# A change to a kernel

A Trainium2 kernel in raw Bass. Each change is traced through the code before it is run; then its result is given, and at the end why.

## The inputs

From the reference program:

~~~python
D_MODEL = 1024
BATCH = 1
SEQ = 1024
DEPTH = 1
GRID_W = 64
CTX_LEN = 256
HEAD_DIM = 64
DIFF_HEADS = 4
DIFF_V_DIM = 2 * HEAD_DIM
GQA_HEADS = 8
GQA_KV_HEADS = 2
MIX_WIDTH = DIFF_HEADS * DIFF_V_DIM + GQA_HEADS * HEAD_DIM
IN_SIZES = (DIFF_HEADS * 2 * HEAD_DIM, DIFF_HEADS * 2 * HEAD_DIM, DIFF_HEADS * DIFF_V_DIM,
            GQA_HEADS * HEAD_DIM, GQA_KV_HEADS * HEAD_DIM, GQA_KV_HEADS * HEAD_DIM)
IN_WIDTH = sum(IN_SIZES)
ROPE_THETA = 10000.0
Q_BLOCK = 128
N_EXPERTS = 64
N_GROUPS = 8
TOPK_GROUPS = 4
TOP_K = 8
EXPERT_DIM = 256
SHARED_DIM = 256
ROUTED_SCALE = 2.5
EXPERT_BLOCK = 256
N_MOD = 6
EPS = 1e-6
kernel_name = "hybrid_diffattn_gqa_moe_dit_block"
_drawn_inputs = setup_inputs
def setup_inputs(seed: int = 0) -> dict:
    key = jax.random.key(seed)
    ks = jax.random.split(key, 32)
    f32 = jnp.float32
    def nrm(k, shape, scale):
        return jax.random.normal(k, shape, f32) * scale
    def gain(k, shape):
        return 1.0 + 0.1 * jax.random.normal(k, shape, f32)
    L, D = DEPTH, D_MODEL
    return {
        "x": nrm(ks[0], (BATCH, SEQ, D), 1.0),
        "c": nrm(ks[1], (BATCH, D), 1.0),
        "ctx": nrm(ks[2], (BATCH, CTX_LEN, D), 1.0),
        "c_ctx": nrm(ks[3], (D,), 1.0),
        "w_mod": nrm(ks[4], (L, D, N_MOD * D), D ** -0.5),
        "b_mod": nrm(ks[5], (L, N_MOD * D), 0.02),
        "g_pre_mix": gain(ks[6], (L, D)),
        "g_post_mix": gain(ks[7], (L, D)),
        "w_in": nrm(ks[8], (L, D, IN_WIDTH), D ** -0.5),
        "q_norm_g": gain(ks[9], (L, HEAD_DIM)),
        "k_norm_g": gain(ks[10], (L, HEAD_DIM)),
        "lambda_q1": nrm(ks[11], (L, HEAD_DIM), 0.1),
        "lambda_k1": nrm(ks[12], (L, HEAD_DIM), 0.1),
        "lambda_q2": nrm(ks[13], (L, HEAD_DIM), 0.1),
        "lambda_k2": nrm(ks[14], (L, HEAD_DIM), 0.1),
        "subln_g": gain(ks[15], (L, DIFF_V_DIM)),
        "w_out": nrm(ks[16], (L, MIX_WIDTH, D), MIX_WIDTH ** -0.5),
        "g_pre_ffn": gain(ks[17], (L, D)),
        "g_post_ffn": gain(ks[18], (L, D)),
        "w_router": nrm(ks[19], (L, D, N_EXPERTS), D ** -0.5),
        "router_bias": nrm(ks[20], (L, N_EXPERTS), 0.01),
        "w_exp_gate": nrm(ks[21], (L, N_EXPERTS, D, EXPERT_DIM), D ** -0.5),
        "w_exp_up": nrm(ks[22], (L, N_EXPERTS, D, EXPERT_DIM), D ** -0.5),
        "w_exp_down": nrm(ks[23], (L, N_EXPERTS, EXPERT_DIM, D), EXPERT_DIM ** -0.5),
        "w_sh_gate": nrm(ks[24], (L, D, SHARED_DIM), D ** -0.5),
        "w_sh_up": nrm(ks[25], (L, D, SHARED_DIM), D ** -0.5),
        "w_sh_down": nrm(ks[26], (L, SHARED_DIM, D), SHARED_DIM ** -0.5),
    }
def setup_inputs(seed=0):
    import zlib
    import numpy as np
    out = dict(_drawn_inputs(seed))
    spreads = {}
    factors = {}
    for name, (base, spread) in spreads.items():
        noise = np.random.default_rng([zlib.crc32(name.encode()), seed]).standard_normal(out[name].shape)
        drawn = base * np.exp(spread * noise) if base else spread * noise
        out[name] = __import__('jax').numpy.asarray(drawn.astype(out[name].dtype))
    for name, factor in factors.items():
        out[name] = (out[name] * factor).astype(out[name].dtype)
    return out
~~~

## The kernel

This version passes the check below. Parts that the changes do not touch are left out, as marked.

~~~python
import math
from contextlib import ExitStack
import numpy as np
import concourse.bass as bass
from concourse import mybir
F32 = mybir.dt.float32
F32R = mybir.dt.float32r
BF16 = mybir.dt.bfloat16
I32 = mybir.dt.int32
U32 = mybir.dt.uint32
ALU = mybir.AluOpType
ACT = mybir.ActivationFunctionType
AX = mybir.AxisListType
P = 128
D = 1024
KD = D // P
SEQ, CTX = 1024, 256
NT, NC = SEQ // P, CTX // P
# ... lines 19 to 28 left out
E, FE = 64, 256
# ... lines 30 to 37 left out
WS = 5
# ... lines 39 to 54 left out
def chain(eng, s, start=0):
    n = [0]
    def step(ins):
        n[0] += 1
        ins.then_inc(s, 1)
        eng.wait_ge(s, start + n[0])
# ... lines 61 to 63 left out
def front(b, a, ident, rows, nlam, mhalf, vv, q_d, k_d):
# ... lines 65 to 67 left out
    RAW, WR = 4, 10
# ... lines 69 to 81 left out
    XSLOT = {t: s for s, t in enumerate((2, 3, 4, 5, 6, 7))}
# ... lines 83 to 103 left out
    turn_no = {what: i for i, what in enumerate(turns)}
# ... lines 105 to 107 left out
    with ExitStack() as ph:
# ... lines 109 to 113 left out
        wH = b.sb(ph, "w_in_high", [P, WR, 512], F32R)
# ... lines 115 to 189 left out
        def _(pool):
# ... lines 191 to 199 left out
            for i, t in enumerate(XORDER):
# ... lines 201 to 206 left out
            for r, g in ((G1, "g_post_mix"), (A2, "g_pre_ffn"), (G2, "g_post_ffn")):
                pool.dma_start(rows[:, r], a[g].broadcast_to([P, D])).then_inc(s_gains, 16)
# ... lines 209 to 214 left out
        def _(sp):
# ... lines 216 to 232 left out
            def store(n):
# ... lines 234 to 238 left out
                for part, st in enumerate((sH, sL)):
                    if kind == "q":
                        sp.dma_start(q_d[part, h0:h0 + 2 * pairs, :, (t - NC) * P:(t - NC + 1) * P].rearrange("(j e) d n -> (e d) j n", e=2),
                                     st[:, u, 0:pairs].bitcast(F32)).then_inc(s_st[u], 16)
                    else:
                        for e in range(2):
                            sp.dma_start(k_d[h0 + e:h0 + 2 * pairs:2, part, :, t * P:(t + 1) * P].rearrange("j d n -> d j n"),
# ... lines 246 to 285 left out
        def _(act):
# ... lines 287 to 290 left out
            for j, v in enumerate(("lambda_q1", "lambda_k1", "lambda_q2", "lambda_k2")):
# ... lines 292 to 302 left out
            def w_high(c, k):
# ... lines 304 to 311 left out
                act.activation(wH[:, m % WR, 0:w], raw[:, m % RAW, 0:w], ACT.Copy).then_inc(s_wh, 1)
# ... lines 313 to 321 left out
            def turned_high(n):
# ... lines 323 to 328 left out
                act.activation(sH[:, j % 2, 0:pairs], psT[:, i % 2, 0:pairs * P].rearrange("p (j n) -> p j n", n=P), ACT.Copy,
                               scale=SCALE if kind == "q" else 1.0).then_inc(s_Th, 1)
            def out_chunk(n):
# ... lines 332 to 336 left out
                if kind == "v":
                    act.wait_ge(s_T, turn_no["h", 2, KD - 1] + 1)
                    act.activation(vv[:, t, 0:512], psC[:, n % 4], ACT.Copy).then_inc(s_che, 1)
# ... lines 340 to 343 left out
                if kind == "kv":
                    act.wait_ge(s_T, turn_no["h", 2, KD - 1] + 1)
                    act.activation(vv[:, t, 512:640], psC[:, n % 4, w:w + P], ACT.Copy)
                act.activation(qk[:, n % 2, 0:w], psC[:, n % 4, 0:w], ACT.Copy).then_inc(s_che, 1)
# ... lines 348 to 360 left out
            for n in range(NU + LAG):
# ... lines 362 to 380 left out
                if n in SPREADS and LATER[SPREADS[n]][0] == B2:
# ... lines 382 to 384 left out
                    act.activation(rows[:, r, half * MC:(half + 1) * MC], psB[:], ACT.Copy).then_inc(s_row, 1)
# ... lines 386 to 391 left out
        def _(dve):
# ... lines 393 to 399 left out
            nc.vector.tensor_tensor(silu[:].rearrange("p k c -> p c k"), sg[:], cs[:], ALU.mult).then_inc(s_silu, 1)
# ... lines 401 to 403 left out
            step(nc.vector.tensor_tensor(lamv[:, 0], lamv[:, 0], lamv[:, 1], ALU.mult))
            step(nc.vector.tensor_tensor(lamv[:, 2], lamv[:, 2], lamv[:, 3], ALU.mult))
# ... lines 406 to 425 left out
            def w_low(c, k):
                m, w = c * KD + k, CH[c][1]
                dve.wait_ge(s_wh, m + 1)
                nc.vector.tensor_tensor(wL[:, m % WR, 0:w], raw[:, m % RAW, 0:w], wH[:, m % WR, 0:w].bitcast(F32), ALU.subtract).then_inc(s_wl, 1)
            def h_low(g, k):
# ... lines 431 to 437 left out
                step(nc.vector.tensor_scalar(ht[:, 0:w], psT[:, i % 2, 0:w], mcol[:, who, 1, k:k + 1], mcol[:, who, 0, k:k + 1],
                                             ALU.mult, ALU.add))
                nc.vector.tensor_tensor(hL[:, k, at:at + w], ht[:, 0:w], hH[:, k, at:at + w].bitcast(F32), ALU.subtract).then_inc(s_Tl, 1)
            def turned_low(n):
# ... lines 442 to 445 left out
                nc.vector.scalar_tensor_tensor(sL[:, j % 2, 0:pairs], psT[:, i % 2, 0:pairs * P].rearrange("p (j n) -> p j n", n=P),
                                               SCALE if kind == "q" else 1.0, sH[:, j % 2, 0:pairs].bitcast(F32),
                                               ALU.mult, ALU.subtract).then_inc(s_Tl, 1)
            def head_squares(n):
# ... lines 450 to 454 left out
                step(nc.vector.scalar_tensor_tensor(J, X, 1.0 / HD, X, ALU.mult, ALU.mult))
                nc.vector.tensor_reduce(hss[:, n % 2, 0, 0:nh], J, AX.X, ALU.add).then_inc(s_hv, 1)
            def rotary(n):
# ... lines 458 to 466 left out
                if n in normed:
                    dve.wait_ge(s_rr, n_normed(n) + 1)
                    step(nc.vector.tensor_tensor(X, X, hss[:, n % 2, 1, 0:nh].unsqueeze(2).broadcast_to([P, nh, HD]), ALU.mult))
                    step(nc.vector.tensor_tensor(X, X, gain[:, int(kind == "kv")].unsqueeze(1).broadcast_to([P, nh, HD]), ALU.mult))
# ... lines 471 to 476 left out
                nc.vector.tensor_tensor(Y.rearrange("p (h d) -> p h d", d=HD), X, rt[:, t - NC, 0:1, :].broadcast_to([P, nh, HD]), ALU.mult)
# ... lines 478 to 480 left out
                for f in range(2):
                    for s_ in range(2):
                        ins = nc.vector.tensor_tensor(T5[:, f, :, s_], X5[:, f, :, 1 - s_], S5[:, f, s_:s_ + 1].broadcast_to([P, nh, 16]), ALU.mult)
# ... lines 484 to 494 left out
            nc.vector.scalar_tensor_tensor(mcol[:, :, 1], mcol[:, :, 1], 1.0,
                                           gcol[:].unsqueeze(1).broadcast_to([P, 2, KD]), ALU.add, ALU.mult).then_inc(s_cols, 1)
# ... lines 497 to 503 left out
            for n in range(NU + LAG):
# ... lines 505 to 528 left out
                if n in SPREADS and LATER[SPREADS[n]][0] != B2:
                    j = SPREADS[n]
                    r, half = LATER[j]
                    R = rows[:, r, half * MC:(half + 1) * MC]
                    dve.wait_ge(s_mt, EARLY + j + 1)
                    dve.wait_ge(s_gains, 48)
                    if r == A2:
                        nc.vector.scalar_tensor_tensor(R, psB[:], 1.0, R, ALU.add, ALU.mult).then_inc(s_row, 1)
                    else:
                        nc.vector.tensor_tensor(R, psB[:], R, ALU.mult).then_inc(s_row, 1)
        @block.tensor
        def _(pe):
# ... lines 541 to 546 left out
            def t_h(g, k):
# ... lines 548 to 552 left out
                for e, t in enumerate(tiles):
# ... lines 554 to 576 left out
            for n in range(NU + LAG):
                if n < NU:
# ... lines 579 to 583 left out
                    for k in range(KD):
# ... lines 585 to 589 left out
                        for i, (H, W) in enumerate(((hH, wH), (hL, wH), (hH, wL))):
# ... lines 591 to 614 left out
def attention(b, a, ident, rows, nlam, mhalf, moe, wa, vv, q_d, k_d, o_d, rows_d, slot_d, y2_d):
    nc = b.nc
    mask, total, before, ones, first_row, token = moe
# ... lines 618 to 659 left out
    with ExitStack() as ph:
# ... lines 661 to 705 left out
        S = psS[:].rearrange("p b n -> p (b n)")
# ... lines 707 to 709 left out
        def _(sp):
# ... lines 711 to 719 left out
            sp.dma_start(rows_d, rows[0:1].rearrange("p r n -> p (r n)")).then_inc(s_later, 16)
# ... lines 721 to 734 left out
        def wait_mixed(eng, u, i):
            if i in ON_POOL:
                eng.wait_ge(s_mixp, n_mixp[u] + mixes(u, True).index(i) + 1)
            else:
                eng.wait_ge(s_mixd, n_mixd[u] + mixes(u, False).index(i) + 1)
        @block.gpsimd
        def _(pool):
            def load_k(hd):
                pool.dma_start(k2[:, hd], k_d[hd].rearrange("e d n -> (e d) n")).then_inc(s_k[hd // 2], 16)
            def load_q(u):
# ... lines 745 to 748 left out
                for part, dst in enumerate((qh, ql)):
                    for r in range(2):
                        pool.dma_start(dst[r * HD:(r + 1) * HD, u % 2, 0:nh * w].rearrange("p (c n) -> p c n", n=w),
                                       q_d[part, h0:h0 + nh, :, at:at + w].rearrange("c d n -> d c n")).then_inc(s_q[u % 2], 16)
            def mix(u, i):
# ... lines 754 to 758 left out
                nc.gpsimd.tensor_scalar(B, B, cs[:, n % 4, 1:2], None, ALU.mult).then_inc(s_cs, 1)
# ... lines 760 to 785 left out
        def _(act):
# ... lines 787 to 805 left out
            def out_p(u, kt):
# ... lines 807 to 810 left out
                act.activation(pd[:, g % KEEP], pT(u, kt), ACT.Copy).then_inc(s_ev, 1)
            def out_o(u):
# ... lines 813 to 815 left out
                act.activation(oT[:], psO[:], ACT.Copy).then_inc(s_oT, 1)
# ... lines 817 to 831 left out
        def _(dve):
# ... lines 833 to 840 left out
            def second_scale(u, i):
# ... lines 842 to 846 left out
                nc.vector.scalar_tensor_tensor(cs[:, n % 4, 1:2], sm[:, u % 3, i, 0:1], nlam[:, 0:1], cs[:, n % 4, 0:1],
                                               ALU.mult, ALU.mult).then_inc(s_c, 1)
                if i not in ON_POOL:
                    dve.wait_ge(s_c, n + 1)
                    nc.vector.scalar_tensor_tensor(pr[:, u % 2, i], pb[:, i % 2], cs[:, n % 4, 1:2], pr[:, u % 2, i],
                                                   ALU.mult, ALU.add).then_inc(s_mixd, 1)
            def finish(u):
# ... lines 854 to 857 left out
                if units[u][0] == "d":
                    nc.vector.tensor_tensor(ow[:], psO[:].rearrange("p (t n) -> p t n", n=P),
                                            rs[:].unsqueeze(2).broadcast_to([P, 4, P]), ALU.mult).then_inc(s_of, 1)
                    dve.wait_ge(s_of, u + 1)
                    step(nc.vector.tensor_tensor(oq[:], ow[:], ow[:], ALU.mult))
                    step(nc.vector.tensor_reduce(ms[:, 0], oq[:], AX.X, ALU.add))
                    nc.vector.tensor_scalar(ms[:, 1], ms[:, 0], 1.0 / DIFF_V, EPS, ALU.mult, ALU.add).then_inc(s_ov, 1)
                else:
                    nc.vector.tensor_tensor(ob[:, u % 2, 0:256].rearrange("p (j d) -> p j d", d=HD),
                                            psO[:, 0:256].rearrange("p (j d) -> p j d", d=HD),
                                            rs[:].unsqueeze(2).broadcast_to([P, 4, HD]), ALU.mult).then_inc(s_of, 1)
                    dve.wait_ge(s_of, u + 1)
                    dve.sem_inc(s_o, 1)
            def finish_norm(u):
# ... lines 872 to 874 left out
                step(nc.vector.tensor_tensor(ow[:], ow[:], ms[:, 2].unsqueeze(2).broadcast_to([P, 4, P]), ALU.mult))
                nc.vector.tensor_tensor(ob[:, u % 2].rearrange("p (t n) -> p t n", n=P), ow[:],
                                        sg[:].unsqueeze(1).broadcast_to([P, 4, P]), ALU.mult).then_inc(s_o, 1)
# ... lines 878 to 905 left out
        def _(pe):
            def qk(u, r):
# ... lines 908 to 915 left out
                for at, w in ((0, 512), (512, 512), (1024, 256)) if base % 512 == 0 else ((256, 512), (768, 512), (0, 256)):
                    if w == 256 and n >= 1 and third_bank(*owner[n - 1]) == third_bank(u, r):
                        pe.wait_ge(s_e, n)
                    for part in (qh, ql):
                        last = nc.tensor.matmul(S[:, base + at:base + at + w], part[:, u % 2, cols], k2[:, kv_head(u, r), at:at + w],
                                                start=(part is qh), stop=(part is ql))
# ... lines 922 to 934 left out
            def pv(u, kt):
# ... lines 936 to 945 left out
                else:
                    for half, k in enumerate((kt - 1, kt)):
# ... lines 948 to 962 left out
            qk(1, 1)
            LAG = 3
            for u in range(NU):
                at = rows_at(u)
                for kt in range(KT_N):
                    tr(u, kt)
                    if kt == 1 and u >= 1:
                        back(u - 1)
                    if kt >= LAG:
                        pv(u, kt - LAG)
                    if kt in at:
                        qk(u + 1, at[kt])
                for kt in range(KT_N - LAG, KT_N):
                    if u + 2 < NU:
                        if kt == KT_N - LAG:
                            qk(u + 2, 0)
                        if kt == KT_N - 1:
                            qk(u + 2, 1)
                    pv(u, kt)
            back(NU - 1)
def place(pool, slot_d, p8, token, s_slots, t):
    for k in range(TOPK):
        pool.indirect_dma_start(slot_d, bass.IndirectOffsetOnAxis(ap=p8[:, t % 2, k:k + 1], axis=0), token[:, t:t + 1], None,
# ... lines 986 to 1000 stand in the diff
    NA = wa.shape[1]
    NM = (E - 1) // WS
    G = TABLE // P
    NS = KD // 2
    RING = 8
    K = 1024
    with ExitStack() as ph:
        wH = b.at("w_out_high", [P, KD, D], F32R, 16 * K)
        wL = b.at("w_out_low", [P, KD, D], F32R, 48 * K)
        wb = b.at("w_out_rest", [P, KD - NA, D], F32, 80 * K)
        ot = b.at("o_in", [P, D], F32, 128 * K)
        xr = b.at("x_in", [P, D], F32, 132 * K)
        oH = b.at("oT_high", [P, KD, P], F32R, 136 * K)
        oL = b.at("oT_low", [P, KD, P], F32R, 140 * K)
        x1 = b.at("x1_row", [P, D], F32, 144 * K)
        h2 = b.at("h2_row", [P, D], F32, 148 * K)
        w_g = b.at("w_shared_gu", [P, KD, 2 * FE], F32, 152 * K)
        w_d = b.at("w_shared_down", [P, 2, D], F32, 168 * K)
        hT = b.at("h2T", [P, 4, KD, P], F32, 176 * K)
        aT = b.at("act_T", [P, 2, P], F32, 192 * K)
        ga = b.at("gate_a", [P, FE], F32, 193 * K)
        gb = b.at("gate_b", [P, FE], F32, 194 * K)
        yb = b.at("y_shared", [P, D], F32, 195 * K)
# ... lines 1024 to 1033 left out
        part = b.at("block_numbers", [P, G], F32, small + 2048)
# ... lines 1035 to 1047 left out
        wt = [b.at(f"e_weight{u}", [P, 1], F32, misc + 160 + 32 * u) for u in range(2)]
        xH = b.at("gatheredT_high", [P, KD, P], F32R, 9 * K)
        tab = b.at("block_table", [1, 4, TABW], I32, 13 * K)
        eH = b.at("w_gate_up_high", [P, KD, 2 * FE], F32R, 16 * K)
        eL = b.at("w_gate_up_low", [P, KD, 2 * FE], F32R, 32 * K)
# ... lines 1053 to 1056 left out
        gae = b.at("e_gate_a", [P, FE], F32, 76 * K)
        gbe = b.at("e_gate_b", [P, FE], F32, 77 * K)
        aH = b.at("e_actT_high", [P, 2, P], F32R, 78 * K)
        aL = b.at("e_actT_low", [P, 2, P], F32R, 79 * K)
        ring = b.at("w_experts", [P, WS, 6144], F32, 80 * K)
        xtA = b.at("x1_tiles", [P, 6, D], F32, 176 * K)
        xtB = b.at("x1_tiles_last", [P, 2, D], F32, 80 * K)
        g2 = b.at("gain_row", [P, D], F32, 88 * K)
        yB = b.at("y_tiles_last", [P, 2, D], F32, 92 * K)
        yA = b.at("y_tiles", [P, 6, D], F32, 104 * K)
        yo = b.at("y_tiles_odd", [P, NT, D], F32, 128 * K)
        fj = b.at("f_square", [P, 2, D], BF16, 160 * K)
        fm = b.at("f_mean", [P, 3, NT], F32, 164 * K)
        psT = b.pb(ph, "ps_t", [P, 2, 512])
        psY = b.pb(ph, "ps_y", [P, 2, 512])
        psD = b.pb(ph, "ps_d", [P, 2, 512])
        psR = b.pb(ph, "ps_r", [P, 512])
        psG = b.pb(ph, "ps_g", [P, 512])
        S = {n: b.sem(ph, "r_" + n) for n in (
            "weights", "rest", "wH", "wL", "T", "Te", "oL", "proj", "sqP", "rs1", "x1", "sqX", "rs2", "h2", "logit", "expR", "gu",
            "silu", "act", "down", "yout", "routed", "rows", "dve", "pool")}
        s_o = b.sem(ph, "o_loaded")
        s_xr = b.sem(ph, "xr_loaded")
        s_x1s = b.sem(ph, "x1_stored")
        s_h2s = b.sem(ph, "h2_stored")
        s_ys = b.sem(ph, "y_stored")
        s_cst = b.sem(ph, "t_const")
        s_col = b.sem(ph, "t_cols")
        s_pe = b.sem(ph, "t_counts_then_rows")
        s_tab = b.sem(ph, "t_ready")
        X = {n: b.sem(ph, "e_" + n) for n in (
            "xT", "xH", "xL", "wH", "wL", "wused", "gu", "silu", "act", "aTp", "aH", "dh", "dl",
            "dn", "y", "weight", "rows", "target", "landed", "carry", "zeroed", "ended")}
        s_scat = [b.sem(ph, f"e_scattered{u}") for u in range(2)]
        s_gather = [b.sem(ph, f"e_gathered{u}") for u in range(2)]
        s_index = [b.sem(ph, f"e_index_loaded{u}") for u in range(2)]
        s_sum = b.sem(ph, "f_sum")
        s_sq = b.sem(ph, "f_sq")
        s_rs = b.sem(ph, "f_rs")
        s_out = b.sem(ph, "f_out")
        s_st = b.sem(ph, "f_stored")
        block = ph.enter_context(nc.Block())
        NW = 5
        LAST = NT + LAG + 1
        used = [(E - u + WS - 1) // WS * 48 for u in range(WS)]
        s_odd = [(s_o, NT * 16), (s_xr, NT * 16), (s_w[2], used[2]), (s_w[3], used[3])]
        turns = [("o", 0, 0), ("o", 0, 1)]
        for t in range(LAST + 1):
            if 1 <= t <= NT:
                turns += [("h", t - 1, 0), ("h", t - 1, 1)]
            if t + 1 < NT:
                turns += [("o", t + 1, 0), ("o", t + 1, 1)]
            if 0 <= t - 2 - LAG < NT:
                turns += [("a", t - 2 - LAG, 0)]
            if 2 <= t <= NT + 1:
                turns += [("r", t - 2, 0)]
        turn_no = {what: i for i, what in enumerate(turns)}
        copied = [w for w in turns if w[0] != "r"]
        copy_no = {what: i for i, what in enumerate(copied)}
# ... lines 1116 to 1120 left out
        def read(eng, c, at, hi):
            return eng.value_load(tab[0:1, c, ds(at, 1)], min_val=0, max_val=hi)
        def blocks(eng, body):
            count = eng.value_load(tab[0:1, 3, E:E + 1], min_val=1, max_val=NBLK // 2)
            with eng.Fori(0, count) as i:
# ... lines 1126 to 1133 left out
        def _(sp):
# ... lines 1135 to 1138 left out
            def landed(n):
                sp.wait_ge(s_w[n % WS], (n // WS + 1) * 48)
                sp.sem_inc(X["landed"], 1)
            def finished(n):
                done = read(sp, 3, n, NBLK)
                sp.wait_ge(X["dn"], done * 2 + 1)
# ... lines 1145 to 1149 left out
            sp.dma_start(w_g[:, :, 0:FE], a["w_sh_gate"][0].rearrange("(p k) n -> p k n", k=KD)).then_inc(S["weights"], 16)
            sp.dma_start(w_g[:, :, FE:], a["w_sh_up"][0].rearrange("(p k) n -> p k n", k=KD)).then_inc(S["weights"], 16)
# ... lines 1152 to 1154 left out
            for t in range(LAST + 1):
# ... lines 1156 to 1168 left out
                if t in AHEAD_OF:
                    if t == 1:
                        sp.wait_ge(S["wL"], len(CHUNKS))
                    load_expert(sp, a, ring, s_w, *AHEAD_OF[t])
                if t == NT:
                    sp.dma_start(part[:], a["k_part"]).then_inc(s_cst, 16)
                    sp.dma_start(step_row[:], a["k_steps"].broadcast_to([P, NM])).then_inc(s_cst, 16)
                    landed(0)
                    landed(1)
                if t == NT + 1:
# ... lines 1179 to 1181 left out
                    load_expert(sp, a, ring, s_w, 2)
                if 0 <= t - 2 - LAG < NT:
                    s = t - 2 - LAG
                    sp.wait_ge(S["yout"], 2 * s + 2)
                    sp.dma_start(y_d[0][s * P:(s + 1) * P, :], yb[:]).then_inc(s_ys, 16)
            landed(2)
            sp.wait_ge(s_ys, NT * 16)
            for n in range(3, WS):
                load_expert(sp, a, ring, s_w, n)
            landed(3)
            sp.wait_ge(s_tab, 1)
            for n in range(WS, E):
                finished(n - WS)
                load_expert(sp, a, ring, s_w, n)
                landed(n - 1)
            finished(E - WS)
            sp.dma_start(xtA[:], x1_d[0:6 * P, :].rearrange("(t p) n -> p t n", p=P)).then_inc(s_w[4], 16)
            landed(E - 1)
            finished(E - WS + 1)
            sp.dma_start(xtB[:], x1_d[6 * P:, :].rearrange("(t p) n -> p t n", p=P)).then_inc(s_w[0], 16)
            sp.dma_start(g2[:], rows_d[:, G2 * D:(G2 + 1) * D].broadcast_to([P, D])).then_inc(s_w[0], 16)
            finished(E - WS + 2)
            sp.wait_ge(X["ended"], 1)
            for h in range(3):
                sp.dma_start(yA[:, 2 * h:2 * h + 2], y_d[0][2 * h * P:(2 * h + 2) * P, :].rearrange("(t p) n -> p t n", p=P)).then_inc(s_w[1], 16)
            sp.dma_start(yB[:], y_d[0][6 * P:NT * P, :].rearrange("(t p) n -> p t n", p=P)).then_inc(s_w[1], 16)
            sp.wait_ge(X["ended"], 2)
            for h in range(4):
                sp.dma_start(yo[:, 2 * h:2 * h + 2], y_d[1][2 * h * P:(2 * h + 2) * P, :].rearrange("(t p) n -> p t n", p=P)).then_inc(s_odd[h][0], 16)
            for t in range(NT):
                sp.wait_ge(s_out, t + 1)
                sp.dma_start(out[0, t * P:(t + 1) * P, :], y_tile(t)).then_inc(s_st, 16)
            sp.wait_ge(s_st, NT * 16)
        @block.gpsimd
        def _(pool):
            def rstd1(t):
                m = ms[:, t % 2]
                pool.wait_ge(S["sqP"], 2 * t + 2)
                nc.gpsimd.tensor_tensor(m[:, 2:3], m[:, 0:1], m[:, 1:2], ALU.add).then_inc(S["pool"], 1)
                pool.wait_ge(S["pool"], 3 * t + 1)
                nc.gpsimd.tensor_tensor(m[:, 3:4], m[:, 2:3], mhalf[:, 16:17], ALU.add).then_inc(S["pool"], 1)
                pool.wait_ge(S["pool"], 3 * t + 2)
                nc.gpsimd.tensor_tensor(m[:, 4:5], m[:, 3:4], mhalf[:, 0:1], ALU.pow).then_inc(S["rs1"], 1)
            def rstd2(t):
                m = ms[:, t % 2]
                pool.wait_ge(S["sqX"], t + 1)
                nc.gpsimd.tensor_tensor(m[:, 6:7], m[:, 5:6], mhalf[:, 16:17], ALU.add).then_inc(S["pool"], 1)
                pool.wait_ge(S["pool"], 3 * t + 3)
                nc.gpsimd.tensor_tensor(m[:, 7:8], m[:, 6:7], mhalf[:, 0:1], ALU.pow).then_inc(S["rs2"], 1)
            def index(n, u):
                row = read(pool, 1, n, E * SEQ)
                pool.sem_inc(X["carry"], 1)
                pool.dma_start(ir[:, ds(n & (RING - 1), 1)], slot_d[ds(row, P), :]).then_inc(s_index[u], 16)
            def gather(n, turn, u, first=False):
                pool.wait_ge(s_index[u], turn * 16 + 16)
                if not first:
                    pool.wait_ge(X["xT"], n * 2 - 2)
                    pool.wait_ge(X["weight"], n - 1)
                pool.sem_inc(X["carry"], 1)
                nc.gpsimd.tensor_copy(gi[u][:], ir[:, ds(n & (RING - 1), 1)]).then_inc(X["rows"], 1)
                pool.wait_ge(X["rows"], n + 1)
                pool.sem_inc(X["carry"], 1)
                pool.indirect_dma_start(xg[u][:], None, h2_d, bass.IndirectOffsetOnAxis(ap=gi[u][:, 0:1], axis=0),
                                        bounds_check=SEQ - 1, oob_is_err=False).then_inc(s_gather[u], 16)
            def body(i, n, u):
# ... lines 1247 to 1249 left out
                pool.sem_inc(X["carry"], 1)
                nc.gpsimd.tensor_copy(si[u][:], ir[:, ds(n & (RING - 1), 1)]).then_inc(X["target"], 1)
                pool.wait_ge(X["target"], n + 1)
                pool.wait_ge(X["y"], n * 2 + 4)
                pool.sem_inc(X["carry"], 1)
                pool.indirect_dma_start(y_d[u], bass.IndirectOffsetOnAxis(ap=si[u][:, 0:1], axis=0), ye[u][:], None,
                                        bounds_check=SEQ + P - 1, compute_op=ALU.add).then_inc(s_scat[u], 16)
            for u in range(2):
                pool.dma_start(y_d[u][SEQ:SEQ + P, :], a["k_zeros"][0:P, :]).then_inc(s_scat[u], 16)
            for t in range(NT + 2):
                if t < NT:
                    rstd1(t)
                    rstd2(t)
                if t == NT:
                    pool.wait_ge(S["h2"], NT)
                    for what in xg:
                        nc.gpsimd.memset(what[:], 0.0).then_inc(X["zeroed"], 1)
                if t >= 2:
                    pool.wait_ge(S["rows"], t - 1)
                    place(pool, slot_d, p8, token, s_slots, t - 2)
            pool.wait_ge(s_tab, 1)
            for u in range(2):
                pool.wait_ge(s_slots[u], NT // 2 * TOPK * 16)
            index(0, 0)
            index(1, 1)
            pool.wait_ge(X["zeroed"], 2)
            pool.wait_ge(s_h2s, NT * 16)
# ... lines 1277 to 1289 stand in the diff
                pool.sem_inc(X["ended"], 1)
            for u in range(2):
                pool.wait_ge(s_gather[u], count * 16 + 32)
                pool.wait_ge(s_index[u], count * 16 + 48)
            for t in range(NT):
                pool.wait_ge(s_sq, t + 1)
                nc.gpsimd.tensor_tensor(fm[:, 1, t:t + 1], fm[:, 0, t:t + 1], mhalf[:, 16:17], ALU.add).then_inc(s_rs, 1)
                pool.wait_ge(s_rs, 2 * t + 1)
                nc.gpsimd.tensor_tensor(fm[:, 2, t:t + 1], fm[:, 1, t:t + 1], mhalf[:, 0:1], ALU.pow).then_inc(s_rs, 1)
        @block.scalar
        def _(act):
            def high(i):
                h, k = CHUNKS[i]
                if k >= NA:
                    act.wait_ge(S["rest"], 16)
                act.activation(wH[:, k:k + 2, h * 512:(h + 1) * 512], raw_of(h, k), ACT.Copy).then_inc(S["wH"], 1)
            def out_T(what, dst, w=4):
                n = turn_no[what]
                act.wait_ge(S["T"], n + 1)
                act.activation(dst, psT[:, n % 2, 0:w * P].rearrange("p (k n) -> p k n", n=P), ACT.Copy).then_inc(S["Te"], 1)
            def out_o(t):
                for g in range(2):
                    if t >= 1:
                        act.wait_ge(S["proj"], 2 * t)
                    out_T(("o", t, g), oH[:, 4 * g:4 * g + 4])
            def out_h(t):
                for g in range(2):
                    if t >= 4:
                        act.wait_ge(S["gu"], t - 3)
# ... lines 1319 to 1323 left out
            def square_x(t):
                act.wait_ge(S["sqP"], 2 * t + 2)
                act.wait_ge(S["x1"], t + 1)
                act.activation(junk[:], x1[:], ACT.Square, scale=D ** -0.5, accum_out=ms[:, t % 2, 5:6]).then_inc(S["sqX"], 1)
                act.wait_ge(S["sqX"], t + 1)
            def exp_router(t):
                act.wait_ge(S["logit"], t + 1)
                act.activation(sc[:], psR[:, 0:E], ACT.Exp, scale=-1.0).then_inc(S["expR"], 1)
            def shared_silu(t):
                act.wait_ge(S["gu"], t + 1)
                act.activation(gb[:], psG[:, 0:FE], ACT.Silu).then_inc(S["silu"], 1)
            def y_out(t):
                for h in range(2):
                    act.wait_ge(S["down"], 2 * t + h + 1)
                    if t >= 1:
                        act.wait_ge(s_ys, t * 16)
                    act.activation(yb[:, h * 512:(h + 1) * 512], psD[:, h], ACT.Copy).then_inc(S["yout"], 1)
            def slot_of(n):
                return read(act, 2, n, WS - 1)
            def w_high(n, slot, js, head=False):
                act.wait_ge(X["landed"], read(act, 0, n, E - 1) + 1)
                for j in js:
                    if not head and j < NS - 1:
# ... lines 1347 to 1355 stand in the diff
                    if not head:
                        act.wait_ge(X["gu"], n)
                    act.activation(xH[:, 4 * g:4 * g + 4], psY[:, g].rearrange("p (k n) -> p k n", n=P), ACT.Copy).then_inc(X["xH"], 1)
            def silu(n):
                act.wait_ge(X["gu"], n + 1)
                act.activation(gbe[:], psR[:, 0:FE], ACT.Silu).then_inc(X["silu"], 1)
            def a_high(n):
                act.wait_ge(X["aTp"], n + 1)
                act.activation(aH[:], psG[:, 0:2 * P].rearrange("p (k n) -> p k n", n=P), ACT.Copy).then_inc(X["aH"], 1)
            def down_high(n, slot):
                act.wait_ge(X["dn"], n * 2 + 1)
                act.activation(dh[:].rearrange("p k n -> p (k n)"), ring[:, ds(slot, 1), 4096:6144].rearrange("p o n -> p (o n)"),
                               ACT.Copy).then_inc(X["dh"], 1)
            def body(i, n, u):
                a_high(n)
                down_high(n, slot_of(n))
                slot = slot_of(n + 2)
                w_high(n + 2, slot, range(0, NS - 1))
                silu(n + 1)
                x_high(n + 2)
                w_high(n + 2, slot, range(NS - 1, NS))
                act.wait_ge(s_scat[u], i * 16 + 16)
                for h in range(2):
                    act.wait_ge(X["dn"], n * 2 + (2 + h))
                    act.activation(ye[u][:, h * 512:(h + 1) * 512], psD[:, h], ACT.Copy).then_inc(X["y"], 1)
# ... lines 1381 to 1411 left out
            slot = slot_of(1)
            w_high(1, slot, range(0, NS - 1))
            silu(0)
            x_high(1)
            w_high(1, slot, range(NS - 1, NS))
# ... lines 1417 to 1423 left out
        def _(dve):
            step = chain(dve, S["dve"])
            def low(i):
                h, k = CHUNKS[i]
                dve.wait_ge(S["wH"], i + 1)
                nc.vector.tensor_tensor(wL[:, k:k + 2, h * 512:(h + 1) * 512], raw_of(h, k),
                                        wH[:, k:k + 2, h * 512:(h + 1) * 512].bitcast(F32), ALU.subtract).then_inc(S["wL"], 1)
# ... lines 1431 to 1435 left out
            def residual(t):
# ... lines 1437 to 1443 left out
                step(nc.vector.scalar_tensor_tensor(x1[:], psY[:].rearrange("p b n -> p (b n)"), m[:, 4:5], rows[:, G1], ALU.mult, ALU.mult))
                nc.vector.tensor_tensor(x1[:], x1[:], xr[:], ALU.add).then_inc(S["x1"], 1)
            def modulated(t):
# ... lines 1447 to 1452 left out
                by_row = lambda x: x.rearrange("p (q k) -> p q k", k=KD)
                H = h2[:].rearrange("p (k q) -> p q k", k=KD)
                step(nc.vector.scalar_tensor_tensor(H, by_row(x1[:]), m[:, 7:8], by_row(rows[:, A2]), ALU.mult, ALU.mult))
                nc.vector.tensor_tensor(H, H, by_row(rows[:, B2]), ALU.add).then_inc(S["h2"], 1)
            def shared_act(t):
                dve.wait_ge(S["silu"], t + 1)
                nc.vector.tensor_tensor(ga[:], gb[:], psG[:, FE:2 * FE], ALU.mult).then_inc(S["act"], 1)
            def route(t):
# ... lines 1461 to 1473 left out
                step(nc.vector.tensor_scalar(r8[:, 4], r8[:, 3], -1.0, BIG, ALU.add, ALU.mult))
# ... lines 1475 to 1477 left out
                step(nc.vector.tensor_tensor(v3(m), v3(sel), gm, ALU.mult))
# ... lines 1479 to 1487 left out
                step(nc.vector.tensor_tensor_reduce(out=W, in0=s, in1=rw[:, 3], scale=1.0, scalar=0.0, op0=ALU.mult,
                                                    op1=ALU.add, accum_out=r8[:, 1, 0:1]))
                step(nc.vector.reciprocal(r8[:, 1, 1:2], r8[:, 1, 0:1]))
                nc.vector.tensor_scalar(ew[:, t], W, r8[:, 1, 1:2], ROUTED_SCALE, ALU.mult, ALU.mult).then_inc(S["routed"], 1)
            def slots(t):
# ... lines 1493 to 1495 left out
                step(nc.vector.tensor_tensor(rw[:, 5], rw[:, 4], rw[:, 3], ALU.mult))
# ... lines 1497 to 1499 left out
                nc.vector.tensor_copy(p8[:, t % 2], r8[:, 5]).then_inc(S["rows"], 1)
# ... lines 1501 to 1503 left out
            def table_columns():
                dve.wait_ge(s_pe, 1)
                step(nc.vector.tensor_scalar_add(cf, psR[:, 0:E], P - 1.0))
# ... lines 1507 to 1509 left out
                step(nc.vector.tensor_tensor_scan(cum, one[:], nb, 0.0, ALU.mult, ALU.add))
# ... lines 1511 to 1513 left out
                step(nc.vector.tensor_scalar_add(last[:, 0:1], cum[:, E - 1:E], -1.0))
                step(nc.vector.tensor_scalar(scol, part[:], last[:, 0:1], None, ALU.min))
                step(nc.vector.tensor_tensor(cmp, wide_of(cum), scol.unsqueeze(2).broadcast_to([P, G, E]), ALU.is_le))
                step(nc.vector.tensor_tensor(t0, cmp, wide_of(nb), ALU.mult))
                step(nc.vector.reduce_sum(ex, cmp, AX.X))
                step(nc.vector.reduce_sum(st, t0, AX.X))
                step(nc.vector.tensor_tensor(st, part[:], st, ALU.subtract))
                step(nc.vector.tensor_scalar(r0, st, float(P), float(SEQ), ALU.mult, ALU.min))
                step(nc.vector.tensor_scalar_add(r0, r0, 1.0))
                step(nc.vector.scalar_tensor_tensor(base, ex, float(SEQ), r0, ALU.mult, ALU.add))
                step(nc.vector.tensor_tensor(cmp[:, :, 0:NM], step_row[:].unsqueeze(1).broadcast_to([P, G, NM]),
                                             ex.unsqueeze(2).broadcast_to([P, G, NM]), ALU.is_le))
                step(nc.vector.reduce_sum(kcol, cmp[:, :, 0:NM], AX.X))
                nc.vector.scalar_tensor_tensor(sl, kcol, -float(WS), ex, ALU.mult, ALU.add).then_inc(s_col, 1)
            def table_rows():
                step(nc.vector.tensor_copy(tab[0:1, 3, 0:E], cum[0:1]))
                step(nc.vector.tensor_scalar_add(tab[0:1, 3, E:E + 1], tab[0:1, 3, E - 1:E], 1))
                step(nc.vector.tensor_single_scalar(tab[0:1, 3, E:E + 1], tab[0:1, 3, E:E + 1], 1, ALU.arith_shift_right))
                dve.wait_ge(s_pe, 2)
                for c in range(3):
                    step(nc.vector.tensor_copy(tab[0:1, c], psY[0:1, c // 2, c % 2 * TABLE:c % 2 * TABLE + TABW]))
                dve.sem_inc(s_tab, 1)
            def slot_of(n):
                return read(dve, 2, n, WS - 1)
# ... lines 1538 to 1546 stand in the diff
                    dve.wait_ge(X["xH"], n * 2 + (g + 1))
                    nc.vector.tensor_tensor(xL[:, 4 * g:4 * g + 4], psY[:, g].rearrange("p (k n) -> p k n", n=P),
                                            xH[:, 4 * g:4 * g + 4].bitcast(F32), ALU.subtract).then_inc(X["xL"], 1)
            def weight(n, turn, u):
                dve.wait_ge(s_gather[u], turn * 16 + 16)
                e = read(dve, 0, n, E - 1)
                nc.vector.tensor_scalar_add(wt[u][:], xg[u][:, ds(e + D, 1)], 0.0).then_inc(X["weight"], 1)
# ... lines 1554 to 1560 stand in the diff
                                        aH[:].bitcast(F32), ALU.subtract)
            def down_low(n, slot):
                dve.wait_ge(X["dh"], n + 1)
                nc.vector.tensor_tensor(dl[:].rearrange("p k n -> p (k n)"), ring[:, ds(slot, 1), 4096:6144].rearrange("p o n -> p (o n)"),
                                        dh[:].rearrange("p k n -> p (k n)").bitcast(F32), ALU.subtract).then_inc(X["dl"], 1)
            def body(i, n, u):
                a_low(n)
                down_low(n, slot_of(n))
                slot = slot_of(n + 2)
                w_low(n + 2, slot, range(0, 2))
                gate(n + 1, 1 - u)
                weight(n + 2, i + 1, u)
                x_low(n + 2)
                w_low(n + 2, slot, range(2, NS))
            low(0)
            low(1)
            low_o(0)
            for i in range(2, len(CHUNKS)):
                low(i)
            dve.wait_ge(S["weights"], NW * 16)
            for t in range(LAST + 1):
                s = t - 2 - LAG
                if 2 <= t <= NT + 1:
                    route(t - 2)
# ... lines 1585 to 1588 left out
                    low_o(t + 1)
                if t < NT:
                    residual(t)
                if 2 <= t <= NT + 1:
                    slots(t - 2)
                if t < NT:
                    modulated(t)
                if t == NT:
                    nc.vector.memset(one[:], 1.0)
                    step(nc.vector.memset(onesb[:], 1.0))
                    dve.sem_inc(s_col, 1)
                if t == NT + 1:
                    table_columns()
                if t == LAST - 2:
                    table_rows()
                    dve.wait_ge(s_tab, 1)
                    w_low(0, slot_of(0), range(NS))
            x_low(0)
            weight(0, 0, 0)
            slot = slot_of(1)
            w_low(1, slot, range(0, 2))
            gate(0, 0)
            weight(1, 0, 1)
            x_low(1)
            w_low(1, slot, range(2, NS))
            blocks(dve, body)
            def joined(t):
                if t == 0:
                    dve.wait_ge(s_w[1], used[1] + 64)
                if t % 2 == 0:
                    sem, at = s_odd[t // 2]
                    dve.wait_ge(sem, at + 16)
                nc.vector.tensor_tensor(y_tile(t), y_tile(t), yo[:, t], ALU.add).then_inc(s_sum, 1)
            joined(0)
            joined(1)
            dve.wait_ge(s_w[0], used[0] + 32)
            dve.wait_ge(s_w[4], used[4] + 16)
            for t in range(NT):
                if t + 2 < NT:
                    joined(t + 2)
                dve.wait_ge(s_rs, 2 * t + 2)
                step(nc.vector.scalar_tensor_tensor(y_tile(t), y_tile(t), fm[:, 2, t:t + 1], g2[:], ALU.mult, ALU.mult))
                nc.vector.tensor_tensor(y_tile(t), y_tile(t), x1_tile(t), ALU.add).then_inc(s_out, 1)
        @block.tensor
        def _(pe):
            def free(n):
                if n < 2:
                    return
                kind, t, g = turns[n - 2]
                if kind == "r":
                    pe.wait_ge(S["rows"], t + 1)
                else:
# ... lines 1641 to 1657 left out
            def proj(t, h):
# ... lines 1659 to 1661 left out
                for k in range(KD):
# ... lines 1663 to 1665 left out
                    for j, (A, W) in enumerate(((oH, wH[:, k, cols]), (oH, wL[:, k, cols]), (oL, wH[:, k, cols]))):
                        last = nc.tensor.matmul(psY[:, h], A[:, k], W, start=(k + j == 0), stop=(k == KD - 1 and j == 2))
                last.then_inc(S["proj"], 1)
            def logits(t):
# ... lines 1670 to 1674 left out
                for k in range(KD):
                    last = nc.tensor.matmul(psR[:, 0:E], hT[:, t % 4, k], w_r[:, k], start=(k == 0), stop=(k == KD - 1))
                last.then_inc(S["logit"], 1)
            def shared_gate_up(t):
# ... lines 1679 to 1682 left out
                last.then_inc(S["gu"], 1)
# ... lines 1684 to 1705 left out
            def counts():
                pe.wait_ge(s_col, 1)
                nc.tensor.matmul(psR[:, 0:E], onesb[:], total[:, (NT - 1) % 2], start=True, stop=False)
                nc.tensor.matmul(psR[:, 0:E], onesb[:], mask[:], start=False, stop=True).then_inc(s_pe, 1)
# ... lines 1710 to 1726 left out
            def gate_up(n):
                for j in range(NS):
# ... lines 1729 to 1731 left out
                    for k in (2 * j, 2 * j + 1):
                        nc.tensor.matmul(psR[:], xH[:, k], eH[:, k], start=(k == 0), stop=False)
                        nc.tensor.matmul(psR[:], xH[:, k], eL[:, k], start=False, stop=False)
                        last = nc.tensor.matmul(psR[:], xL[:, k], eH[:, k], start=False, stop=(k == KD - 1))
                    if j < NS - 1:
                        last.then_inc(X["wused"], 1)
                last.then_inc(X["gu"], 1)
            def down(n):
                pe.wait_ge(X["dl"], n + 1)
                pe.wait_ge(X["y"], n * 2 + 2)
                for h in range(2):
                    for j, (A, W) in enumerate(((aH, dh), (aH, dl), (aL, dh))):
# ... lines 1744 to 1746 left out
                    last.then_inc(X["dn"], 1)
            def t_a(n):
                pe.wait_ge(X["act"], n + 1)
                for k in range(2):
                    last = nc.tensor.transpose(psG[:, k * P:(k + 1) * P], gae[:, k * P:(k + 1) * P], ident[:])
# ... lines 1752 to 1784 left out
            pe.sem_inc(X["dn"], 1)
# ... lines 1786 to 1789 left out
def ds(start, size):
    return bass.ds(start, size)
def program(nc, a, out):
# ... lines 1793 to 1801 left out
    with ExitStack() as top:
# ... lines 1803 to 1812 left out
        with ExitStack() as kv:
            rows = b.sb(kv, "mod_rows", [P, 4, D])
            vv = b.sb(kv, "values", [P, KT_N, VW])
            front(b, a, ident, rows, nlam, mhalf, vv, q_d, k_d)
            K = 1024
# ... lines 1818 to 1820 left out
            attention(b, a, ident, rows, nlam, mhalf, moe, wa, vv, q_d, k_d, o_d, rows_d, slot_d, y_d[1])
            tail(b, a, ident, rows, mhalf, moe, wa, p8, s_slots, s_w, o_d, x1_d, h2_d, y_d, slot_d, rows_d, out)
# ... lines 1823 to 1859 left out
~~~

## The check

Each version is built for the chip and then run in the instruction-level simulator with its race detector on. The run must end, and the outputs must be finite and agree with the reference within bounds. A version can fail by a data race, a semaphore race, a deadlock, NaN or inf, wrong values, a read of memory that it has not written, or a refusal by the build. The simulator fills memory that was never written with NaN and refuses most reads of bytes that still belong to an earlier tile. The race detector takes semaphore waits and drains, with what follows from them, as order. Queue order serves between TensorE's matmuls and transposes, except in the row-tile case below; on another engine it does not order a compute instruction's write after an earlier compute instruction's read, whatever the distance. It also counts as data races, when nothing orders them, two engines on one PSUM bank and 32-partition quadrant, reads included; two matmuls from different row tiles of one tiling mode into one bank and quadrant; and two Pool instructions in which different Q7 cores both read or both write the same 16 partitions, the cores being counted from each operand's start partition. A wait on an engine's compute instruction covers its earlier compute instructions. Most reads of SBUF or PSUM bytes last written under another tensor's name are refused, padding included.

## Change 1, to the kernel above

~~~diff
--- before.py
+++ after.py
@@ -986,15 +986,13 @@
                                 bounds_check=E * SEQ).then_inc(s_slots[t % 2], 16)
 def load_expert(eng, a, ring, s_w, n, parts=range(3)):
     u, s = n % WS, s_w[n % WS]
-    gu = ring[:, u, 0:4096].rearrange("p (k n) -> p k n", k=KD)
-    for part in parts:
-        if part == 0:
-            eng.dma_start(gu[:, :, 0:FE], a["w_exp_gate"][0, n].rearrange("(p k) n -> p k n", k=KD)).then_inc(s, 16)
-        if part == 1:
-            eng.dma_start(gu[:, :, FE:], a["w_exp_up"][0, n].rearrange("(p k) n -> p k n", k=KD)).then_inc(s, 16)
-        if part == 2:
-            eng.dma_start(ring[:, u, 4096:6144].rearrange("p (k n) -> p k n", k=2),
-                          a["w_exp_down"][0, n].rearrange("(k p) n -> p k n", p=P)).then_inc(s, 16)
+    for part, name in enumerate(("w_exp_gate", "w_exp_up", "w_exp_down")):
+        if part in parts:
+            eng.dma_start(ring[:, u, part * 2048:(part + 1) * 2048], a[name][0, n].rearrange("(p k) n -> p (k n)", p=P)).then_inc(s, 16)
+def raw_slice(ring, slot, j):
+    return ring[:, ds(slot, 1), 0:4096].rearrange("p o (a k n) -> p (o a) k n", a=2, k=KD)[:, :, 2 * j:2 * j + 2]
+def split_slice(w, j):
+    return w[:, 2 * j:2 * j + 2].rearrange("p k (a n) -> p a k n", a=2)
 def tail(b, a, ident, rows, mhalf, moe, wa, p8, s_slots, s_w, o_d, x1_d, h2_d, y_d, slot_d, rows_d, out):
     nc = b.nc
     mask, total, before, ones, first_row, token = moe
@@ -1277,13 +1275,13 @@
             pool.wait_ge(S["rest"], (NT + 1) * 16)
             gather(0, 0, 0, True)
             gather(1, 0, 1, True)
-            pool.wait_ge(s_ys, NT * 16)
             for n in range(2, 6):
                 if n >= 4:
                     pool.wait_ge(s_index[n % 2], n // 2 * 16)
                 index(n, n % 2)
             gather(2, 1, 0)
             gather(3, 1, 1)
+            pool.wait_ge(s_ys, NT * 16)
             count = blocks(pool, body)
             for u in range(2):
                 pool.wait_ge(s_scat[u], count * 16 + 16)
@@ -1347,9 +1345,7 @@
                         act.wait_ge(X["wused"], n * (NS - 1) + (j + 2 - NS))
                     if not head and j == NS - 1:
                         act.wait_ge(X["gu"], n)
-                    act.activation(eH[:, 2 * j:2 * j + 2].rearrange("p k n -> p (k n)"),
-                                   ring[:, ds(slot, 1), 1024 * j:1024 * j + 1024].rearrange("p o n -> p (o n)"),
-                                   ACT.Copy).then_inc(X["wH"], 1)
+                    act.activation(split_slice(eH, j), raw_slice(ring, slot, j), ACT.Copy).then_inc(X["wH"], 1)
             def x_high(n, head=False):
                 for g in range(2):
                     act.wait_ge(X["xT"], n * 2 + (g + 1))
@@ -1538,9 +1534,7 @@
             def w_low(n, slot, js):
                 for j in js:
                     dve.wait_ge(X["wH"], n * NS + (j + 1))
-                    nc.vector.tensor_tensor(eL[:, 2 * j:2 * j + 2].rearrange("p k n -> p (k n)"),
-                                            ring[:, ds(slot, 1), 1024 * j:1024 * j + 1024].rearrange("p o n -> p (o n)"),
-                                            eH[:, 2 * j:2 * j + 2].rearrange("p k n -> p (k n)").bitcast(F32),
+                    nc.vector.tensor_tensor(split_slice(eL, j), raw_slice(ring, slot, j), split_slice(eH, j).bitcast(F32),
                                             ALU.subtract).then_inc(X["wL"], 1)
             def x_low(n):
                 for g in range(2):
@@ -1554,7 +1548,9 @@
             def gate(n, u):
                 dve.wait_ge(X["weight"], n + 1)
                 dve.wait_ge(X["silu"], n + 1)
-                nc.vector.scalar_tensor_tensor(gae[:], gbe[:], wt[u][:, 0:1], psR[:, FE:2 * FE], ALU.mult, ALU.mult).then_inc(X["act"], 1)
+                by_row = lambda x: x.rearrange("p (q k) -> p q k", k=2)
+                nc.vector.scalar_tensor_tensor(gae[:].rearrange("p (k q) -> p q k", k=2), by_row(gbe[:]), wt[u][:, 0:1],
+                                               by_row(psR[:, FE:2 * FE]), ALU.mult, ALU.mult).then_inc(X["act"], 1)
             def a_low(n):
                 dve.wait_ge(X["aH"], n + 1)
                 nc.vector.tensor_tensor(aL[:], psG[:, 0:2 * P].rearrange("p (k n) -> p k n", n=P),
~~~

### Trace

1. The diff in order.
   - `load_expert`: ring slot u, parts 0/1/2 now go to elements 0:2048, 2048:4096, 4096:6144. The sources become "(p k) n -> p (k n)". Semaphore `s_w[n % WS]`, 16 per part.
   - New `raw_slice` and `split_slice`: views of `ring` and of `eH`/`eL`.
   - Pool prologue: `pool.wait_ge(s_ys, NT * 16)` moves from before index 2..5 and gathers 2, 3 to just before `blocks(pool, body)`.
   - `w_high` (ACT) and `w_low` (DVE): same waits and increments, new operand views.
   - `gate` (DVE): `gae` written through "(k q) -> q k", `gbe` and `psR[:, FE:2 * FE]` read as "(q k)".

2. Load shapes. Gate of expert n is [1024, 256]. With p=128, k is 8 and each partition takes 8*256 = 2048 contiguous elements, rows 8p..8p+7. Up is the same. Down is [256, 1024], k=2, so again 2048 elements, rows 2p and 2p+1. Destinations are 2048 wide, 8 KiB each, filling the slot of 6144 (24 KiB). Last n=63: u=3, inside `[P, 5, 6144]`. Each side has one contiguous run per partition, far below the descriptor limit.

3. Do the partial calls keep the semaphore count? The old loop was `for part in parts`; the new one filters 0, 1, 2 by `if part in parts`. A full call gives 48, as `landed` expects: `(n // WS + 1) * 48`. A call for a subset yields the same number of increments. The contents of `AHEAD_OF` are left out. Gate formerly touched alternate 1 KiB pieces of the slot's first 16 KiB; now it touches the first 8 KiB. At t=1 the printed `sp.wait_ge(S["wL"], len(CHUNKS))` covers the old contents of `wb` before the load. For whole-slot loads the bytes are exactly the old 24 KiB. Nothing printed shows a new overlap.

4. Do raw and split views name matching elements? `ring[:, ds(slot, 1), 0:4096]` is [P, 1, 4096]. Splitting gives a=2 (step 2048), k=8 (step 256), n=256. After `[:, :, 2 * j:2 * j + 2]` it is [P, 2, 2, 256].
   - j=0: gate rows k=0,1 at 0..511, up rows at 2048..2559.
   - j=1: starts at 512 and 2560.
   - j=3: gate 1536..2047, up 3584..4095.
   `split_slice(eH, j)` takes [P, 2, 512] and gives a step 256, k step 512, n step 1, also [P, 2, 2, 256]. Element (a, k, n) lands at `eH[:, 2j+k, a*256+n]`: gate in columns 0:256, up in 256:512. That is what `psR[:, 0:FE]` for Silu and `psR[:, FE:2 * FE]` need. Contraction row 8p+k is the same as before, so `xH[:, k]` still pairs with it.

5. Are these operands legal? The view has three free dimensions beside the partition. The Trainium skill's page on DVE scalar operands describes the two-tensor layout as three 3-D patterns, and its SBUF page keeps partitions out of the step pairs and in a separate channel count. So 2 x 2 x 256 fits, and steps 2048, 512, 256 fit 16 bits. All later steps remain within a partition's row. The merge `(o a)` joins an axis of size 1 of step 6144; the former `(o n)` joined the same size-1 axis over a run of 1024, likewise not adjacent. Fixed slicing adds 512*j elements to the register offset, ending at 4096 at most. `bitcast(F32)` from F32R keeps the width and shape.

6. Do slice waits still cover the bytes? `eH` pair j is the same set of bytes as before: rows 2j, 2j+1 complete. For n=1, j=0, ACT waits `wused >= 3 + (0+2-4) = 1`, the matmuls of block 0 on pair 0; j=2 waits 3; j=3 waits `gu >= 1`. `w_low` waits `wH >= n*4 + j + 1`: 1..4 for block 0, 5..8 for block 1. Raw reads for slice j now span both halves of the slot, yet ACT first waits `X["landed"] >= e + 1`, incremented after all 48 of that slot. DVE follows ACT through `wH`. A half-filled slot is therefore never read.

7. Can SP overwrite a slot under the wider raw reads? `finished(n - WS)` waits `dn >= done * 2 + 1`. PE starts `dn` at 1 by `pe.sem_inc(X["dn"], 1)`, so this is both halves of down for the expert's last block. Down waits `dl`, which on DVE comes after that block's `w_low`; the gate-up copies are earlier too. This also holds for a middle expert and for E-WS at the tail.

8. Does the down contraction match the new row order? `dh[:, k]` partition p now holds weight row 2p+k. `gate` writes position k*128+q from column 2q+k. First: q=0, k=0 is 0 from 0; q=0, k=1 is 128 from 1. Middle: q=64, k=1 is 192 from 129. Last: q=127, k=1 is 255 from 255. `t_a` transposes columns k*128..k*128+127 into `psG` block k, so partition q of that block is activation 2q+k. This pairs with row 2q+k. `aH` and `aL` both derive from that `psG`, so high and low terms agree. The shared expert uses `ga` and `w_d`, neither altered.

9. `gate` operands: output 128 x 2 with steps 1 and 128, inputs 128 x 2 with steps 2 and 1, all 256 elements. Only one tensor input is in PSUM; the scalar `wt[u]` is SBUF. The output is SBUF F32. Waits `weight` and `silu`, and the increment of `act`, are kept. All of `gae` is written before `t_a` waits `act`. The instruction count is unchanged.

10. What did the moved wait protect? `s_ys >= 128` means the shared outputs have reached `y_d[0]`. The first accumulating scatter is in `body`, after the new place, so the accumulate does not meet a pending store. In between, `index` reads `slot_d` (the `s_slots` waits precede) and writes `ir` columns 2..5; `gather` reads `h2_d` (`s_h2s` and `rest` waits precede).
    - gather(2): `s_index[0] >= 32`, `xT >= 2`, `weight >= 1`: `xg[0]` and its old consumers are done.
    - gather(3): `s_index[1] >= 32`, `xT >= 4`, `weight >= 2`.
    - index(4) waits `s_index[0] >= 32` and index(5) `s_index[1] >= 32`, so loads on each semaphore stay separate.
    The placement of `ir`, `gi` and `xg` is left out, but the same tiles are written by index 0/1 and gather 0/1 ahead of the wait in both versions.

11. Could the earlier gathers deadlock? They wait on PE transposes and DVE weights of blocks 0 and 1, which need gathers 0 and 1, already issued. The `s_ys` stores depend on `yout` from ACT and are issued by SP; no printed line makes them need Pool's later work. SP's own `s_ys` wait precedes slots 3 and 4, as before.

12. Weighing: values pair up in gate-up and in down, the counts are unchanged, and the y accumulate remains behind `s_ys`. The riskiest new access is the register-offset `raw_slice` read across both slot halves, closed by `act.wait_ge(X["landed"], ...)` and by the equal [P, 2, 2, 256] shapes. The residual doubt is the unprinted `AHEAD_OF` and builder handling of the view. The forecast is a pass.

Verdict before the run: it passes the check (chance of passing: 88 in 100).

### Result

The version failed with a data race.

~~~text
RaceCondition: Single-core race (core 0)
WRITE(y_tiles_odd_8807) without proper synchronization with prior op READ(w_experts_8801) which is DVE instruction #2133, but this WRITE is only synchronized with DVE instructions through #2130. The current op is SDMA packets on HWDGE queue of SP (qSPDynamicHW) engines 0,1,2,3,4,5,6,7,8,9,10,11,12,13,14,15 (#465 on engine 0).
Prior Instruction I-12517 : DVE TensorTensor out=[dt.float32r@w_gate_up_low_8791_set+2048:[[4096, 128], [256, 2], [512, 2], [1, 256]]] in=[dt.float32@w_experts_8801_set:R[DVE_tmp_12522][[30720, 128], [2048, 2], [1, 512]], dt.float32@w_gate_up_high_8790_set+2048:[[4096, 128], [256, 2], [512, 2], [1, 256]]] op=AluOpType.subtract  update:S[e_wL]++1
Current Instruction I-10114 :  SP DMACopy out=[dt.float32@y_tiles_odd_8807_set+6144:[[8192, 128], [1024, 2], [1, 1024]]] in=[dt.float32@y_scratch1_set+786432:[[1024, 128], [131072, 2], [1, 1024]]] queue=qSPDynamicHW mode=Copy oob_is_err=True cce_op=AluOpType.bypass single_packet=False ant_dge_precooked=True  update:S[e_weights_loaded3]+=16
~~~

## Trying a fix

The write is the `yo` load h=3 on `s_w[3]`: offset 6144 puts it at 152K to 160K, ring slot 3's first 2048 elements. The read is `w_low` for j=2 (`eL` offset 2048) on DVE, #2133. `body` prefetches two blocks past the end, with slot numbers clamped to the last expert's. Formerly j=2 and 3 read elements 2048:4096, clear of `yo`; `raw_slice` makes them read gate elements 1024:2048 too. #2130 fits the last `weight`, which Pool likely awaits through a left-out `gather`; two `x_low` instructions follow, then #2133. So `ended` covers j=0 and 1 only. A repair must put all `w_low` reads before `ended`; waiting in Pool, where `count` is at hand, guards every load behind `ended` and keeps the new layout.

~~~diff
--- before.py
+++ after.py
@@ -1284,4 +1284,5 @@
             pool.wait_ge(s_ys, NT * 16)
             count = blocks(pool, body)
+            pool.wait_ge(X["wL"], count * (2 * NS) + 2 * NS)
             for u in range(2):
                 pool.wait_ge(s_scat[u], count * 16 + 16)
~~~

DVE raises `wL` 2 * NS times before the loop and 2 * NS times per iteration, so the wait asks for exactly the total. `ended` then follows j=2 and 3 of the last block, and SP's `yo` loads follow `ended`. ACT's raw reads precede its `ye` copies, which the scatters await. The last `w_low` needs nothing that Pool does after the loop, so a deadlock is unlikely. What remains is a later wrong value that the race hid. Chance of passing: 90 in 100.

The patched version passed the check.

The run confirms that the wait on the full `wL` total removes the race and that no second fault follows; it was not run on a chip. "A repair must put all `w_low` reads before `ended`" is too strong: only the last `yo` copy needs that. The patch orders more than needed, giving up `yA`, `yB` and earlier `yo` loads beside the final splits. The `gather` call was guessed.

## Why change 1 failed

A wait on an engine's compute instruction covers that instruction and its earlier compute instructions, none later: the check's own rule. Before the change, the look-ahead splits after `weight` read bytes that no `yo` copy writes, and those before it were covered by that wait.

The late DVE result is dead: the last `gate` is for `n + 1`, one block short. So the race is real, yet by the printed code only the checker objects.

The trace in hindsight. Step 7 stopped short. Its argument holds for the experts it names, "a middle expert and for E-WS at the tail", but it let `finished(n - WS)` stand for every raw read. SP never calls `finished` for experts 62 and 63 in the printed tail, and `dn` says nothing about a split made two blocks ahead with no later `down`.

Step 6 noticed that raw reads "now span both halves of the slot" but tested only the load before them, not the overwrite after them. No step placed `yo` against slot 3. Step 12 named the right access, `raw_slice`, and closed it with `landed`, which guards only the load. The moved `s_ys` wait of steps 10 and 11 is not blamed by the message, and the patched version passes with it still moved.

To carry over. When a change alters which bytes of a reused buffer each slice reads, check its reads, the last look-ahead ones included, against whatever later overwrites those bytes, under another name too, and find which instruction the overwriter's wait really reaches.
